# A change to a kernel

A Trainium2 kernel in raw Bass. Each change is traced through the code before it is run; then its result is given, and at the end why.

## The inputs

From the reference program:

~~~python
D_MODEL = 1024
BATCH = 1
SEQ = 1024
DEPTH = 1
DEC_BATCH = 1
DEC_SEQ = 32
PAST_LEN = 512
CHUNK = 64
D_PLE = 256
D_MIX = D_MODEL
D_A = D_MIX // 4
H_A = 4
GMLP_CHUNK = 128
D_B = D_MIX // 4
CONV_W = 3
D_C = D_MIX // 2
H_C = 4
DV_C = D_C // H_C
DK_C = DV_C // 2
GATE_RANK = 16
GATE_TAU = 16.0
D_FF = 2816
EPS = 1e-6
SPLIT_SIZES = (D_A, D_A, D_B, D_B, D_B, H_C * DK_C, H_C * DK_C, D_C, D_C, GATE_RANK)
P_TOT = sum(SPLIT_SIZES)
SPLIT_IDX = tuple(int(s) for s in np.cumsum(SPLIT_SIZES)[:-1])
kernel_name = "hybrid_streaming_gmlp_conv_gla_step"
_drawn_inputs = setup_inputs
def setup_inputs(seed: int = 0) -> dict:
    key = jax.random.key(seed)
    ks = jax.random.split(key, 32)
    def nrm(k, shape, scale=1.0):
        return jax.random.normal(k, shape, jnp.float32) * scale
    def gain(k, shape):
        return 1.0 + 0.05 * jax.random.normal(k, shape, jnp.float32)
    return {
        "x_prompt": nrm(ks[0], (BATCH, SEQ, D_MODEL)),
        "x_sample": nrm(ks[1], (DEC_BATCH, DEC_SEQ, D_MODEL)),
        "p_prompt": nrm(ks[2], (DEPTH, BATCH, SEQ, D_PLE)),
        "p_sample": nrm(ks[3], (DEPTH, DEC_BATCH, DEC_SEQ, D_PLE)),
        "state_conv": nrm(ks[4], (DEPTH, DEC_BATCH, CONV_W - 1, D_B)),
        "state_gla": nrm(ks[5], (DEPTH, DEC_BATCH, H_C, DK_C, DV_C), 0.5),
        "norm_ffn1": gain(ks[6], (DEPTH, D_MODEL)),
        "w_ffn1_gate": nrm(ks[7], (DEPTH, D_MODEL, D_FF), D_MODEL ** -0.5),
        "w_ffn1_up": nrm(ks[8], (DEPTH, D_MODEL, D_FF), D_MODEL ** -0.5),
        "w_ffn1_down": nrm(ks[9], (DEPTH, D_FF, D_MODEL), D_FF ** -0.5),
        "norm_mix": gain(ks[10], (DEPTH, D_MODEL)),
        "w_in": nrm(ks[11], (DEPTH, D_MODEL, P_TOT), D_MODEL ** -0.5),
        "w_s": nrm(ks[12], (DEPTH, H_A, GMLP_CHUNK, GMLP_CHUNK), GMLP_CHUNK ** -0.5),
        "b_s": 1.0 + 0.01 * jax.random.normal(ks[13], (DEPTH, H_A, GMLP_CHUNK), jnp.float32),
        "conv_w": nrm(ks[14], (DEPTH, CONV_W, D_B), CONV_W ** -0.5),
        "w_gate2": nrm(ks[15], (DEPTH, GATE_RANK, H_C * DK_C), GATE_RANK ** -0.5),
        "b_gate2": nrm(ks[16], (DEPTH, H_C * DK_C), 0.1),
        "gla_norm": gain(ks[17], (DEPTH, D_C)),
        "w_o": nrm(ks[18], (DEPTH, D_MIX, D_MODEL), D_MIX ** -0.5),
        "norm_ffn2": gain(ks[19], (DEPTH, D_MODEL)),
        "w_ffn2_gate": nrm(ks[20], (DEPTH, D_MODEL, D_FF), D_MODEL ** -0.5),
        "w_ffn2_up": nrm(ks[21], (DEPTH, D_MODEL, D_FF), D_MODEL ** -0.5),
        "w_ffn2_down": nrm(ks[22], (DEPTH, D_FF, D_MODEL), D_FF ** -0.5),
        "norm_ple": gain(ks[23], (DEPTH, D_MODEL)),
        "w_ple_gate": nrm(ks[24], (DEPTH, D_MODEL, D_MODEL), D_MODEL ** -0.5),
        "w_ple_proj": nrm(ks[25], (DEPTH, D_PLE, D_MODEL), D_PLE ** -0.5),
        "final_norm": gain(ks[26], (D_MODEL,)),
    }
def setup_inputs(seed=0):
    import zlib
    import numpy as np
    out = dict(_drawn_inputs(seed))
    spreads = {}
    factors = {'b_s': 8.0, 'gla_norm': 3.966, 'norm_ffn2': 3.879, 'norm_ple': 8.0}
    for name, (base, spread) in spreads.items():
        noise = np.random.default_rng([zlib.crc32(name.encode()), seed]).standard_normal(out[name].shape)
        drawn = base * np.exp(spread * noise) if base else spread * noise
        out[name] = __import__('jax').numpy.asarray(drawn.astype(out[name].dtype))
    for name, factor in factors.items():
        out[name] = (out[name] * factor).astype(out[name].dtype)
    return out
~~~

## The kernel

This version passes the check below. Parts that the changes do not touch are left out, as marked.

~~~python
from contextlib import ExitStack
import concourse.bass as bass
from concourse import mybir
P = 128
F32 = mybir.dt.float32
F32R = mybir.dt.float32r
ALU = mybir.AluOpType
ACT = mybir.ActivationFunctionType
def hybrid_trunk(nc, a, o):
    (y_prompt, y_sample, conv_prompt, gla_prompt, conv_sample, gla_sample, v_sample) = o
    depth, batch, seq, d_ple = a["p_prompt"].shape
    _, dec_batch, dec, d = a["x_sample"].shape[0:1] + a["x_sample"].shape[0:1] + a["x_sample"].shape[1:]
    assert depth == 1 and batch == 1 and dec_batch == 1
    ff = a["w_ffn1_gate"].shape[2]
    T = seq + dec
    KT = d // P
    FT = ff // P
    NB = 3
    TB = T // NB
    assert TB * NB == T and TB <= 512 and FT % 2 == 0
    NTILE = seq // P
    heads, dk, dv = a["state_gla"].shape[2:]
    L = 64
    NPAIR = heads // 2
# ... lines 25 to 33 left out
    STEP = 6
    SET_A, SET_B = 0, 1
# ... lines 36 to 61 left out
    u_va = [take_unit(g) for g in g_va]
# ... lines 63 to 68 left out
    u_r = u_big[NTILE:] + [take_unit(g) for g in g_r[1:]]
# ... lines 70 to 74 left out
    FIN_TILES = [range(0, TB // P), range(TB // P, 2 * TB // P), range(2 * TB // P, NTILE + 1)]
    u_ple = [take_unit(g) for g in g_gate]
    TILE_ENDS = [-(-(b + 1) * TB // P) for b in range(NB)]
# ... lines 78 to 89 left out
        s, count = done[n - 2 + STEP]
        return s, count - STEP + STEP * i
    ctx = ExitStack()
    with ctx:
        base = (nc.sbuf_base + 63) // 64 * 64
        top = [base]
        def at(name, shape, dt=F32, offset=None):
            n = 4
            for s in shape[1:]:
                n *= s
            if offset is None:
                offset = top[0]
                top[0] += (n + 31) // 32 * 32
            return nc.alloc_sbuf_tensor_at(name, shape, dt, offset=offset)
# ... lines 104 to 111 left out
        acc = at("acc", [P, T])
        ident = at("ident", [P, P])
        ones = at("ones", [P, P])
        rows = at("rows", [P, P])
# ... lines 116 to 123 stand in the diff
        tg = at("tg", [P, T])
        sg = at("sg", [P, T])
        sr = at("sr", [P, T])
# ... lines 127 to 138 left out
        diag = sq[:, 0, :]
        top[0] = phase
        mix = at("mix", [P, 12, T])
        K_, KE, V_, VA, Q_ = 0, 2, 4, 8, 10
        st_a = at("st_a", [P, 10, P])
# ... lines 144 to 149 left out
        bias = at("bias", [P, NPAIR, P])
# ... lines 151 to 162 left out
        reset = acc
        flat = mix[:].rearrange("p a b -> p (a b)")
# ... lines 165 to 171 stand in the diff
        ps = ctx.enter_context(nc.psum_tensor("ps", [P, 8, 512], F32))
        SETS = (0, 3)
        x_dram = nc.dram_tensor("x_spill", [P, KT, T], F32).ap()
        def sem(name):
            return ctx.enter_context(nc.semaphore(name))
# ... lines 177 to 188 left out
        cols_set = sem("cols_set")
# ... lines 190 to 192 left out
        x_sq = sem("x_sq")
        xh_used = sem("xh_used")
        xg_hi = sem("xg_hi")
# ... lines 196 to 202 stand in the diff
        r_full = sem("r_full")
        r_set = sem("r_set")
# ... lines 205 to 251 left out
        ya_set = sem("ya_set")
# ... lines 253 to 263 stand in the diff
        y_lo = sem("y_lo")
# ... lines 265 to 272 left out
        ple_set = sem("ple_set")
        x_added = sem("x_added")
        gf_in = sem("gf_in")
        last_gate = sem("last_gate")
        last_proj = sem("last_proj")
        last_scaled = sem("last_scaled")
        last_sig = sem("last_sig")
        last_ple = sem("last_ple")
        last_added = sem("last_added")
        fin_full = sem("fin_full")
        fin_sq = sem("fin_sq")
        fin_root = sem("fin_root")
        fin_inv = sem("fin_inv")
# ... lines 286 to 298 left out
        def y_of(k):
            return mix[:, (VA, VA + 1, Q_, Q_ + 1, V_, V_ + 1, V_ + 2, V_ + 3)[k], :]
# ... lines 301 to 309 stand in the diff
        def wait_copied(eng, n):
            by_act = sum(t < n for t in BY_ACT)
            if n > by_act:
                eng.wait_ge(xt_dve, n - by_act)
            if by_act:
                eng.wait_ge(xt_act, by_act)
        def fin_ps(t):
            b = (6, 0, 2)[t % 3]
            return ps[:, b:b + 2, :]
        def fin_row(t):
            return slice(0, P) if t < NTILE else slice(P - dec, P)
# ... lines 321 to 340 left out
        def _(sp):
# ... lines 342 to 385 left out
            load(u_gl, column_tile(a["w_in"], slice(COL_GL, COL_GL + rank)),
                 dst=wst[u_gl % 2][:, :, 0:rank])
# ... lines 388 to 390 left out
            for i, c in enumerate(tiles):
                load(u_va[0] + i, column_tile(a["w_in"], slice(c * P, c * P + P)))
                if i == 0:
                    for j in range(KT):
                        s, use = ffn1.down(j)
# ... lines 396 to 402 stand in the diff
                        sp.dma_start(bias[64 * (h % 2):64 * (h % 2) + 64, h // 2, :],
                                     a["b_s"][0, h:h + 1, :].broadcast_to([64, P])).then_inc(mix_in, 16)
# ... lines 405 to 408 left out
                    sp.dma_start(ws_in[:], a["w_s"][0].rearrange("h i j -> i h j")).then_inc(ws_landed, 16)
            sp.wait_ge(s0_set, NTILE)
            sp.wait_ge(s1_set, NTILE + 1)
            sp.wait_ge(va_n_set, NTILE + 1)
# ... lines 413 to 455 left out
        def _(pool):
# ... lines 457 to 467 left out
            def ffn_pairs(before):
                def pair(i):
                    n = before + i
                    first = isinstance(n, int) and n == 0
# ... lines 472 to 476 left out
            pool.memset(ones[:], 1.0).then_inc(ones_set, 1)
            pool.memset(eps[:], EPS).then_inc(ones_set, 1)
            pool.memset(ident[:], 0.0).then_inc(ones_set, 1)
# ... lines 480 to 482 left out
            pool.wait_ge(w_hi, 1)
# ... lines 484 to 490 stand in the diff
                        ).then_inc(reset_set, 1)
# ... lines 492 to 530 left out
            for c in range(2):
                pool.memset(zp[:, c, 0:2], 0.0)
                first = row_of["state_conv"] + c
# ... lines 534 to 536 left out
                pool.tensor_tensor(zp[:, c, seq + 4:ZW], late[:, 2 + c, seq:T], late[:, 4 + c, seq:T],
                                   ALU.mult).then_inc(z_set, 1)
# ... lines 539 to 543 left out
            def y_b(c):
                pool.wait_ge(conv_acc, 2 * c + 2)
                pool.tensor_tensor(mix[:, Q_ + c, 0:seq], cacc[:, 0:seq], late[:, c, 0:seq], ALU.mult)
                pool.tensor_tensor(mix[:, Q_ + c, seq:T], cacc[:, seq + 2:T + 2], late[:, c, seq:T],
# ... lines 548 to 554 stand in the diff
            y_b(0)
# ... lines 556 to 562 left out
            for j in range(KT - 1):
                pool.wait_ge(ple_set, j + 1)
                pool.tensor_tensor(x[:, j, :], x[:, j, :], h32[:], ALU.add).then_inc(x_added, 1)
        @block.scalar
        def _(act):
            def split_hi(n, i=0, width=P):
                b = n % 2
                act.wait_ge(w_landed[b], 16 * (n // 2 + 1 + STEP // 2 * i))
                wait_used(act, n, i)
                act.activation(wh[b][:, :, 0:width], wst[b][:, :, 0:width], ACT.Copy).then_inc(w_hi, 1)
            def x_square(t):
                w = P if t < NTILE else dec
                src = xin[:, t, :] if t < NTILE else xin_s[0:dec, :]
                act.wait_ge(x_in[t], 16)
                if t > 0:
                    act.wait_ge(x_sq, t)
                act.activation(sg[0:w, 0:d], src, ACT.Square, accum_out=ss[0:w, t:t + 1]).then_inc(x_sq, 1)
            def x_hi(norm, j):
# ... lines 581 to 609 stand in the diff
                    act.wait_ge(g_silu_r, k)
# ... lines 611 to 614 left out
            def ffn(f, before, norm, extra=None):
                def pair(i, first=False, last=False):
                    n = f.unit
# ... lines 618 to 626 stand in the diff
                    if not first:
                        split_hi(n + 2, i)
# ... lines 629 to 645 left out
            def p_copies():
                for g in range(NROUND):
                    act.wait_ge(p_full, g + 1)
# ... lines 649 to 655 stand in the diff
# ... lines 656 to 658 left out
                copied = TILE_ENDS[blk]
                if blk == 0:
                    split_hi(ffn1.unit)
                    act.wait_ge(cols_set, 1)
                wait_copied(act, copied)
# ... lines 664 to 672 stand in the diff
                pair(i)
            pair(PAIRS - 1, last=True)
# ... lines 675 to 681 stand in the diff
                s, use = g_z[c]
                act.wait_ge(full[s], use + 1)
                act.activation(mix[:, KE + c, :].rearrange("p (b n) -> p b n", b=NB), banks(s), ACT.Abs,
                               bias=cols[:, row_of["b_gate2"] + c:row_of["b_gate2"] + c + 1]
                               ).then_inc(z_abs, 1)
            for c in range(NPAIR):
                act.wait_ge(z_abs, c + 1)
                act.activation(mix[:, KE + c, :], mix[:, KE + c, :], ACT.Exp, scale=-1.0).then_inc(z_exp, 1)
# ... lines 690 to 702 left out
            def mixers(p, e, w=P):
                t = 2 * p + e
                first = isinstance(t, int) and t == 0
# ... lines 706 to 724 left out
                act.activation(ln[0:w, 8:9], ln[0:w, 7:8], ACT.Sqrt, bias=eps[0:w]).then_inc(ln_root, 1)
                act.wait_ge(o_full, t + 1)
                act.activation(mix[:, V_:V_ + heads, bass.ds(t * P, w)],
                               ps[:, 6, :].rearrange("p (h i) -> p h i", h=heads)[:, :, 0:w], ACT.Copy
                               ).then_inc(o_set, 1)
# ... lines 730 to 745 stand in the diff
                    act.wait_ge(yb_set, c)
                tap = row_of["conv_w"] + c
                act.activation(cacc, zp[:, c, 0:ZW - 2], ACT.Copy, scale=cols[:, tap:tap + 1]
                               ).then_inc(conv_begun, 1)
# ... lines 750 to 753 left out
            def y_part(k):
                if k < KT - 1:
                    act.wait_ge(xh_used, k + 1)
                else:
                    act.wait_ge(full[g_r[3][0]], g_r[3][1] + 1)
                if k < 2:
                    act.wait_ge(ya_set, k + 1)
                elif k < 4:
                    act.wait_ge(yb_set, k - 1)
                else:
                    act.wait_ge(yc_set, k - 3)
                act.activation(xh[:, k, :], y_of(k), ACT.Copy).then_inc(y_hi, 1)
# ... lines 766 to 780 stand in the diff
# ... lines 781 to 808 left out
            for j in range(KT):
                if j == 0:
# ... lines 811 to 818 stand in the diff
                        act.wait_ge(ple_set, j)
                    act.activation(sg[:], tg[:], ACT.Sigmoid).then_inc(gate_sig, 1)
            def last_sigmoid(blk):
                cs = slice(blk * TB, blk * TB + TB)
                if blk == 0:
# ... lines 824 to 846 stand in the diff
# ... lines 847 to 851 left out
            def x_lo(norm, j):
# ... lines 853 to 872 stand in the diff
                    k = before + i
                    nh = (1 + NB) * k
# ... lines 875 to 885 left out
# ... lines 886 to 892 stand in the diff
                    dve.wait_ge(full[SET_B], at_step(f.b + 1, i))
# ... lines 894 to 900 left out
                    for blk in range(NB):
                        cs = slice(blk * TB, blk * TB + TB)
                        if blk < NB - 1:
                            dve.wait_ge(up_block, (NB - 1) * k + blk + 1)
# ... lines 905 to 928 left out
            for blk in range(NB):
# ... lines 930 to 937 left out
                copied = TILE_ENDS[blk]
# ... lines 939 to 958 left out
            def keep(use, slot):
                src = result(use)
                dve.tensor_tensor(blocks(mix[:, slot, :]), src, blocks(r[:]), ALU.mult
                                  ).then_inc(free[use[0]], 1)
# ... lines 963 to 969 stand in the diff
# ... lines 970 to 975 left out
            dve.tensor_copy(ws_t[:], ps[:, 6, :].rearrange("p (h i) -> p h i", h=heads)).then_inc(ws_set, 1)
# ... lines 977 to 1020 left out
            def mixers(p, e, w=P):
# ... lines 1022 to 1076 left out
                if not sample:
# ... lines 1078 to 1086 left out
                    dve.tensor_tensor(blocks(late[:, bass.ds(t, 1), :].rearrange("p a n -> p (a n)")),
                                      banks(SET_A), blocks(r[:]), ALU.mult).then_inc(free[SET_A], 1)
# ... lines 1089 to 1092 left out
            def scale_r(h):
# ... lines 1094 to 1096 left out
                else:
# ... lines 1098 to 1123 stand in the diff
                    if m > 1:
                        dve.wait_ge(conv_acc, 2 * c + m - 1)
                    tap = row_of["conv_w"] + 2 * m + c
                    dve.scalar_tensor_tensor(cacc, zp[:, c, m:m + ZW - 2], cols[:, tap:tap + 1], cacc,
                                             ALU.mult, ALU.add).then_inc(conv_acc, 1)
            def y_part(k):
                dve.wait_ge(y_hi, k + 1)
# ... lines 1131 to 1155 stand in the diff
            y_part(KT - 1)
# ... lines 1157 to 1180 left out
            for j in range(KT):
                if j == 0:
                    finish_norm(3)
# ... lines 1184 to 1190 stand in the diff
                if j > 0:
                    dve.wait_ge(gate_sig, j)
                dve.tensor_tensor(blocks(tg[:]), src, blocks(r[:]), ALU.mult).then_inc(free[SET_A], 1)
# ... lines 1194 to 1197 left out
                dve.tensor_tensor(blocks(h32[:]), src, blocks(sg[:]), ALU.mult).then_inc(ple_set, 1)
# ... lines 1199 to 1205 left out
            def last_tile_added(blk):
# ... lines 1207 to 1211 left out
                dve.tensor_tensor(h32[:, cs], ps[:, 2 * blk + 1, 0:TB], sg[:, cs], ALU.mult
                                  ).then_inc(last_ple, 1)
# ... lines 1214 to 1223 stand in the diff
                dve.scalar_tensor_tensor(y_out(t)[rs].rearrange("p (b n) -> p b n", b=2), fin_ps(t)[rs],
                                         ricol[rs, t:t + 1], g_final[rs].rearrange("p (b n) -> p b n", b=2),
                                         ALU.mult, ALU.mult).then_inc(fin_set, 1)
            for blk in range(NB):
                last_gate_scaled(blk)
                last_tile_added(blk)
# ... lines 1230 to 1237 stand in the diff
            def mm(out, w_, x_, start, stop, skip=False):
# ... lines 1239 to 1253 left out
            def project(n, s, i=0, ready=None, hooks={}, by_block=None, tell_used=False):
                pe.wait_ge(w_lo, at_step(n + 1, i))
                b = n % 2
                def tile(k, blks):
                    return three_passes(lambda blk: ps[:, SETS[s] + blk, 0:TB], wh[b][:, k, :],
                                        wl[b][:, k, :], xh[:, k, :], xl[:, k, :], blks, k == 0, k == KT - 1)
                if by_block is not None:
                    for blk in range(NB):
                        for k in range(KT):
                            last = tile(k, (blk,))
                        last.then_inc(up_block if blk < NB - 1 else full[s], 1)
                    return
                for k in range(KT):
                    if ready is not None:
                        pe.wait_ge(ready[0], ready[1] + k + 1)
                    last = tile(k, range(NB))
                    if k == KT - 1:
                        last.then_inc(full[s], 1)
                    elif tell_used:
# ... lines 1273 to 1301 stand in the diff
                    nh = (1 + NB) * k
                    n = f.unit
# ... lines 1304 to 1315 stand in the diff
                    project(n + 3, SET_B, i, by_block=True)
                    for j in range(KT):
# ... lines 1318 to 1320 left out
                        if j == 1:
                            pe.wait_ge(h_set, nh + 1 + NB)
# ... lines 1323 to 1337 left out
                        else:
                            last_mm = down(1, range(NB))
                        last_mm.then_inc(full[s], 1)
# ... lines 1341 to 1346 stand in the diff
                w = P if t < NTILE else dec
                src = xin[:, t, :] if t < NTILE else xin_s[0:dec, :]
                for j in range(KT):
                    last = pe.transpose(x_ps(t)[:, j, 0:w], src[:, j * P:j * P + P], ident[0:w, 0:w])
                last.then_inc(xt_full, 1)
            def rows_as_columns(n):
                pe.transpose(ps[:, 7, 0:n], rows[0:n, :], ident[0:n, 0:n]).then_inc(rows_t, 1)
# ... lines 1354 to 1359 left out
            rows_as_columns(KT)
# ... lines 1361 to 1367 stand in the diff
                    if (blk, k) in beside:
# ... lines 1369 to 1381 stand in the diff
            with pe.Fori(1, PAIRS - 1) as i:
                pair(i)
            pair(PAIRS - 1, last=True)
            def project_rank(n, s):
                pe.wait_ge(w_lo, n + 1)
                for k in range(KT):
# ... lines 1388 to 1395 left out
                    if k == 6:
                        norm_sums(1)
# ... lines 1398 to 1408 stand in the diff
            pe.wait_ge(mix_in, 16 * 8)
# ... lines 1410 to 1422 left out
            def mixers(p, e, w=P):
                t = 2 * p + e
                first = isinstance(t, int) and t == 0
# ... lines 1426 to 1503 left out
            over_token_tiles(pe, mixers)
# ... lines 1505 to 1525 stand in the diff
                wait_free(*g_r[h])
# ... lines 1527 to 1546 left out
            def ple_proj(j, blks, bank):
                for c in range(2):
# ... lines 1549 to 1561 stand in the diff
                    pe.wait_ge(wp_lo, 1)
# ... lines 1563 to 1570 stand in the diff
                t0 = t * P if t < NTILE else T - P
                for j in range(KT):
                    last = pe.transpose(fin_ps(t)[:, j // 4, j % 4 * P:j % 4 * P + P], x[:, j, t0:t0 + P],
# ... lines 1574 to 1593 stand in the diff
                out_tile(t)
# ... lines 1595 to 1599 left out
def kernel(**inputs):
# ... lines 1601 to 1609 left out
    depth, _, seq, _ = inputs["p_prompt"].shape
    d = inputs["x_prompt"].shape[2]
    _, batch, dec, _ = inputs["p_sample"].shape
    heads, dk, dv = inputs["state_gla"].shape[2:]
# ... lines 1614 to 1621 left out
~~~

## The check

Each version is built for the chip and then run in the instruction-level simulator with its race detector on. The run must end, and the outputs must be finite and agree with the reference within bounds. A version can fail by a data race, a semaphore race, a deadlock, NaN or inf, wrong values, a read of memory that it has not written, or a refusal by the build. The simulator fills memory that was never written with NaN and refuses most reads of bytes that still belong to an earlier tile.

## Change 1, to the kernel above

~~~diff
--- before.py
+++ after.py
@@ -116,8 +116,8 @@
         cols = at("cols", [P, 48])
         eps = at("eps", [P, 1])
         ss = at("ss", [P, 9])
-        rcol = at("rcol", [P, 4 * 9])
-        ricol = at("ricol", [P, 4 * 9])
+        rcol = at("rcol", [P, 9])
+        ricol = at("ricol", [P, 9])
         phase = top[0]
         hh = at("hh", [P, 2, T], F32R)
         hl = at("hl", [P, 2, T], F32R)
@@ -165,7 +165,7 @@
         ZW = T + 4
         zp = flat[:, 0:2 * ZW].rearrange("p (c t) -> p c t", c=2)
         cacc = flat[:, 2 * ZW:3 * ZW - 2]
-        diag_o = st_a[:].rearrange("p a b -> p (a b)")[:, 0:T]
+        o_den = st_a[:].rearrange("p a b -> p (a b)")[:, 0:T]
         r_gate = at("r_gate", [P, T], offset=ke_n.manual_sbuf_range[0])
         osq = acc
         assert ke_n.manual_sbuf_range[0] + T * 4 <= a_t.manual_sbuf_range[1] and 3 * ZW <= 4 * T
@@ -196,7 +196,9 @@
         xg_lo = sem("xg_lo")
         sq_set = sem("sq_set")
         sq_added = sem("sq_added")
-        rs_cols = sem("rs_cols")
+        sums_full = sem("sums_full")
+        roots_set = sem("roots_set")
+        r_inverse = sem("r_inverse")
         rms_set = sem("rms_set")
         inv_set = sem("inv_set")
         diag_set = sem("diag_set")
@@ -253,11 +255,9 @@
         yb_set = sem("yb_set")
         yc_set = sem("yc_set")
         osq_set = sem("osq_set")
-        os_cols = sem("os_cols")
-        orms_set = sem("orms_set")
+        osums_full = sem("osums_full")
+        oroots_set = sem("oroots_set")
         oinv_set = sem("oinv_set")
-        odiag_set = sem("odiag_set")
-        or_full = sem("or_full")
         o_normed = sem("o_normed")
         r_silu = sem("r_silu")
         y_hi = sem("y_hi")
@@ -301,9 +301,11 @@
         g_final = pnat[:].rearrange("p a b -> p (a b)")[:, 0:d]
         def y_out(t):
             return (sq if t % 4 < 2 else p_t)[:, t % 2, 0:d]
-        X_BANKS = [(3, 5, 1)[t % 3] if t < TILE_ENDS[1] else (3, 5)[t % 2] for t in range(NTILE + 1)]
+        X_BANKS = [(3, 5, 1)[t % 3] if t < TILE_ENDS[1] else (3, 5)[t % 2] for t in range(NTILE)] + [7]
         def x_ps(t):
             b = X_BANKS[t]
+            if t == NTILE:
+                return ps[:, b, 0:KT * dec].rearrange("p (j n) -> p j n", n=dec)
             return ps[:, b:b + 2, :].rearrange("p b (j n) -> p (b j) n", n=P)
         def rows_of(t):
             return slice(t * P, min(t * P + P, T))
@@ -396,7 +398,7 @@
                         sp.wait_ge(free[s], released[s][use])
                         sp.dma_start(x_dram[:, j, :], x[:, j, :]).then_inc(spilled, 16)
                 if i == 1:
-                    sp.wait_ge(rs_cols, 1)
+                    sp.wait_ge(sums_full, 2)
                     for m in range(2):
                         sp.dma_start(w2[m * rank:m * rank + rank, :], a["w_gate2"][0]).then_inc(mix_in, 16)
                     for h in range(heads):
@@ -484,7 +486,7 @@
             pool.tensor_tensor(wl[0][:], wst[0][:], wh[0][:].bitcast(F32), ALU.subtract).then_inc(w_lo, 1)
             ffn_pairs(0)
             add_squares(1)
-            pool.wait_ge(rs_cols, 1)
+            pool.wait_ge(sums_full, 2)
             pool.memset(reset[:], 1.0).then_inc(reset_set, 1)
             pool.wait_ge(reset_set, 1)
             pool.memset(reset[:].rearrange("p (b n) -> p b n", n=dec)[:, 0:T // dec:L // dec, 0:1], 0.0
@@ -548,7 +550,7 @@
                                    ALU.mult).then_inc(yb_set, 1)
             def y_c(h):
                 pool.wait_ge(r_silu, h + 1)
-                pool.wait_ge(o_normed, 2 * h + 2)
+                pool.wait_ge(o_normed, h + 1)
                 pool.tensor_tensor(mix[:, V_ + h, :], mix[:, V_ + h, :], r_gate[:], ALU.mult
                                    ).then_inc(yc_set, 1)
             y_a(0)
@@ -581,29 +583,33 @@
                 act.activation(xh[:, j, :], x[:, j, :], ACT.Copy, scale=gain(norm, j)).then_inc(xg_hi, 1)
             def square(norm, j):
                 if j == 0 and norm > 1:
-                    act.wait_ge(rs_cols, norm - 1)
+                    act.wait_ge(sums_full, 2 * (norm - 1))
                 if j > 2:
                     act.wait_ge(sq_added, (KT - 1) * (norm - 1) + j - 2)
                 act.activation(acc[:] if j == 0 else sq[:, j % 2, :], x[:, j, :], ACT.Square
                                ).then_inc(sq_set, 1)
-            def norm_roots(norm):
-                if norm == 0:
-                    for t in range(TILE_ENDS[1] - 1, NTILE + 1):
-                        x_square(t)
-                    act.wait_ge(x_sq, NTILE + 1)
-                    sums_ = ss
-                else:
-                    act.wait_ge(rs_cols, norm)
-                    sums_ = ps[:, 6, :]
-                act.activation(rcol[:, 0:NTILE], sums_[:, 0:NTILE], ACT.Sqrt, bias=eps[:], scale=1.0 / d)
-                act.activation(rcol[0:dec, NTILE:NTILE + 1], sums_[0:dec, NTILE:NTILE + 1], ACT.Sqrt,
+            def first_roots():
+                for t in range(TILE_ENDS[0] + 1, NTILE + 1):
+                    x_square(t)
+                act.wait_ge(x_sq, NTILE + 1)
+                act.activation(rcol[:, 0:NTILE], ss[:, 0:NTILE], ACT.Sqrt, bias=eps[:], scale=1.0 / d)
+                act.activation(rcol[0:dec, NTILE:NTILE + 1], ss[0:dec, NTILE:NTILE + 1], ACT.Sqrt,
                                bias=eps[0:dec], scale=1.0 / d).then_inc(rms_set, 1)
-            def norm_copies(norm):
-                act.wait_ge(r_full, 2 * norm + 1)
+            def first_copies():
+                act.wait_ge(r_full, 1)
                 act.activation(r[:, 0:seq].rearrange("p (b n) -> p b n", b=2), ps[:, 6:8, :], ACT.Copy
                                ).then_inc(r_set, 1)
-                act.wait_ge(r_full, 2 * norm + 2)
+                act.wait_ge(r_full, 2)
                 act.activation(r[:, seq:T], ps[:, 6, 0:dec], ACT.Copy).then_inc(r_set, 1)
+            def roots(dst, count, n, full_, signal):
+                act.wait_ge(full_, count + 1)
+                act.activation(dst[:, 0:seq].rearrange("p (b n) -> p b n", b=2), ps[:, 6:8, :], ACT.Sqrt,
+                               bias=eps[:], scale=1.0 / n).then_inc(signal, 1)
+                act.wait_ge(full_, count + 2)
+                act.activation(dst[:, seq:T], ps[:, 6, 0:dec], ACT.Sqrt, bias=eps[:], scale=1.0 / n
+                               ).then_inc(signal, 1)
+            def norm_roots(norm):
+                roots(r, 2 * (norm - 1), d, sums_full, roots_set)
             def silu(f, q, i, k):
                 act.wait_ge(free[SET_A], at_step(released[SET_A][f.a + q], i))
                 if not (isinstance(k, int) and k == 0):
@@ -618,9 +624,13 @@
                     k = before + i
                     split_hi(n + 1, i)
                     if first:
-                        norm_roots(norm)
-                        split_hi(n + 2, i)
-                        norm_copies(norm)
+                        if norm == 0:
+                            first_roots()
+                            split_hi(n + 2, i)
+                            first_copies()
+                        else:
+                            norm_roots(norm)
+                            split_hi(n + 2, i)
                     if last and extra:
                         extra()
                     silu(f, 0, i, 2 * k)
@@ -649,7 +659,9 @@
                     w = min(4 * P, T - 4 * P * g)
                     act.activation(p_t[:, :, 4 * P * g:4 * P * g + w], ps[:, 6:8, 0:w], ACT.Copy
                                    ).then_inc(p_copied, 1)
-            copied = squared = 0
+            for t in range(TILE_ENDS[0]):
+                x_square(t)
+            copied, squared = 0, TILE_ENDS[0]
             for blk in range(NB):
                 for t in range(copied, TILE_ENDS[blk]):
                     if t in BY_ACT:
@@ -664,9 +676,8 @@
                 cs = slice(blk * TB, blk * TB + TB)
                 for j in range(KT):
                     act.activation(xh[:, j, cs], x[:, j, cs], ACT.Copy, scale=gain(0, j)).then_inc(xg_hi, 1)
-                for t in range(squared, TILE_ENDS[blk] - 1 if blk < NB - 1 else squared):
-                    x_square(t)
-                    squared = t + 1
+                if blk == 1:
+                    x_square(squared)
             pair = ffn(ffn1, 0, 0)
             pair(0, first=True)
             with act.Fori(1, PAIRS - 1) as i:
@@ -675,7 +686,6 @@
             split_hi(u_va[0])
             norm_roots(1)
             split_hi(u_va[1])
-            norm_copies(1)
             split_hi(u_qkv[0])
             split_hi(u_qkv[1])
             for c in range(NPAIR):
@@ -730,16 +740,12 @@
             over_token_tiles(act, mixers)
             def o_square(h):
                 if h > 0:
-                    act.wait_ge(os_cols, h)
+                    act.wait_ge(osums_full, 2 * h)
                 act.activation(osq[:], mix[:, V_ + h, :], ACT.Square).then_inc(osq_set, 1)
-            def o_roots():
-                act.wait_ge(os_cols, heads)
-                by_head = [t.rearrange("p (h t) -> p h t", h=heads)
-                           for t in (rcol[:], ps[:, 6, 0:heads * (NTILE + 1)])]
-                act.activation(by_head[0][:, :, 0:NTILE], by_head[1][:, :, 0:NTILE], ACT.Sqrt,
-                               bias=eps[:], scale=1.0 / dv)
-                act.activation(by_head[0][0:dec, :, NTILE], by_head[1][0:dec, :, NTILE], ACT.Sqrt,
-                               bias=eps[0:dec], scale=1.0 / dv).then_inc(orms_set, 1)
+            def o_roots(h):
+                if h > 0:
+                    act.wait_ge(o_normed, h)
+                roots(o_den, 2 * h, dv, osums_full, oroots_set)
             def conv_first(c):
                 act.wait_ge(z_set, c + 1)
                 if c > 0:
@@ -766,15 +772,18 @@
             act.wait_ge(o_set, NTILE + 1)
             act.wait_ge(g_cum, 2)
             o_square(0)
+            o_roots(0)
             o_square(1)
             conv_first(0)
             split_hi(u_r[2])
+            o_roots(1)
             o_square(2)
+            o_roots(2)
             o_square(3)
-            o_roots()
+            conv_first(1)
+            split_hi(u_r[3])
+            o_roots(3)
             gate_silu(0)
-            split_hi(u_r[3])
-            conv_first(1)
             gate_silu(1)
             split_hi(u_wo[0])
             y_part(0)
@@ -811,8 +820,6 @@
                     norm_roots(3)
                 if j < KT - 1:
                     split_hi(u_ple[j + 1])
-                if j == 0:
-                    norm_copies(3)
                 if j < KT - 1:
                     act.wait_ge(free[SET_A], released[SET_A][g_gate[j][1]])
                     if j > 0:
@@ -824,23 +831,30 @@
                     act.wait_ge(ple_set, KT - 1)
                 act.wait_ge(last_scaled, blk + 1)
                 act.activation(sg[:, cs], tg[:, cs], ACT.Sigmoid).then_inc(last_sig, 1)
-            def token_rms(t):
+            def token_square(t):
                 rs = fin_row(t)
                 act.wait_ge(fin_full, t + 1)
                 if t > 0:
-                    act.wait_ge(fin_inv, t)
-                act.activation(sr[rs, 0:d], fin_ps(t)[rs], ACT.Square, accum_out=rcol[rs, 0:1]
+                    act.wait_ge(fin_sq, t)
+                act.activation(sr[rs, 0:d], fin_ps(t)[rs], ACT.Square, accum_out=ss[rs, t:t + 1]
                                ).then_inc(fin_sq, 1)
+            def token_root(t):
+                rs = fin_row(t)
                 act.wait_ge(fin_sq, t + 1)
-                act.activation(rcol[rs, 1:2], rcol[rs, 0:1], ACT.Sqrt, bias=eps[rs], scale=1.0 / d
+                act.activation(rcol[rs, t:t + 1], ss[rs, t:t + 1], ACT.Sqrt, bias=eps[rs], scale=1.0 / d
                                ).then_inc(fin_root, 1)
             last_sigmoid(0)
             last_sigmoid(1)
             for t in FIN_TILES[0]:
-                token_rms(t)
+                token_square(t)
+            for t in FIN_TILES[0]:
+                token_root(t)
+            token_square(FIN_TILES[1][0])
             last_sigmoid(2)
-            for t in [*FIN_TILES[1], *FIN_TILES[2]]:
-                token_rms(t)
+            token_root(FIN_TILES[1][0])
+            for t in [*FIN_TILES[1][1:], *FIN_TILES[2]]:
+                token_square(t)
+                token_root(t)
         @block.vector
         def _(dve):
             def split_lo(n, i=0, width=P):
@@ -853,20 +867,26 @@
                 dve.wait_ge(xg_hi, xg_before(norm) + j + 1)
                 dve.scalar_tensor_tensor(xl[:, j, :], x[:, j, :], gain(norm, j), xh[:, j, :].bitcast(F32),
                                          ALU.mult, ALU.subtract).then_inc(xg_lo, 1)
-            def on_diagonals(dg, n_set, h=0):
-                c0 = h * (NTILE + 1)
-                dve.tensor_tensor(dg[:, 0:seq].rearrange("p (t n) -> p t n", n=P),
-                                  ident[:].unsqueeze(1).broadcast_to([P, NTILE, P]),
-                                  ricol[:, c0:c0 + NTILE].unsqueeze(2).broadcast_to([P, NTILE, P]), ALU.mult)
-                dve.tensor_scalar(dg[0:dec, seq:T], ident[0:dec, 0:dec],
-                                  ricol[0:dec, c0 + NTILE:c0 + NTILE + 1], None, ALU.mult).then_inc(n_set, 1)
             def finish_norm(norm):
-                dve.wait_ge(rms_set, norm + 1)
+                if norm > 0:
+                    dve.wait_ge(roots_set, 2 * norm)
+                    dve.reciprocal(r[:], r[:]).then_inc(r_inverse, 1)
+                    return
+                dve.wait_ge(rms_set, 1)
                 dve.reciprocal(ricol[:, 0:NTILE], rcol[:, 0:NTILE])
                 dve.reciprocal(ricol[0:dec, NTILE:NTILE + 1], rcol[0:dec, NTILE:NTILE + 1]
                                ).then_inc(inv_set, 1)
-                dve.wait_ge(inv_set, norm + 1)
-                on_diagonals(diag, diag_set)
+                dve.wait_ge(inv_set, 1)
+                dve.tensor_tensor(diag[:, 0:seq].rearrange("p (t n) -> p t n", n=P),
+                                  ident[:].unsqueeze(1).broadcast_to([P, NTILE, P]),
+                                  ricol[:, 0:NTILE].unsqueeze(2).broadcast_to([P, NTILE, P]), ALU.mult)
+                dve.tensor_scalar(diag[0:dec, seq:T], ident[0:dec, 0:dec], ricol[0:dec, NTILE:NTILE + 1],
+                                  None, ALU.mult).then_inc(diag_set, 1)
+            def wait_r(norm):
+                if norm > 0:
+                    dve.wait_ge(r_inverse, norm)
+                else:
+                    dve.wait_ge(r_set, 2)
             def ffn(f, before, norm):
                 def pair(i, first=False, last=False):
                     n = f.unit
@@ -886,7 +906,7 @@
                     if first:
                         finish_norm(norm)
                         split_lo(n + 2, i)
-                        dve.wait_ge(r_set, 2 * norm + 2)
+                        wait_r(norm)
                     scale_gate(0)
                     if not first:
                         split_lo(n + 2, i)
@@ -963,7 +983,7 @@
             split_lo(u_va[0])
             finish_norm(1)
             split_lo(u_va[1])
-            dve.wait_ge(r_set, 4)
+            wait_r(1)
             s, use = g_gl
             dve.wait_ge(full[s], use + 1)
             dve.tensor_tensor(blocks(gl), banks(s)[0:2 * rank], blocks(r[0:2 * rank]), ALU.mult
@@ -1098,26 +1118,13 @@
                     dve.wait_ge(o_full, NTILE + 1)
                 dve.tensor_tensor(blocks(r_gate[:]), src, blocks(r[:]), ALU.mult
                                   ).then_inc(free[g_r[h][0]], 1)
-            def o_invert():
-                dve.wait_ge(orms_set, 1)
-                by_head = [t[:].rearrange("p (h t) -> p h t", h=heads) for t in (ricol, rcol)]
-                dve.reciprocal(by_head[0][:, :, 0:NTILE], by_head[1][:, :, 0:NTILE])
-                dve.reciprocal(by_head[0][0:dec, :, NTILE], by_head[1][0:dec, :, NTILE]
-                               ).then_inc(oinv_set, 1)
-                dve.wait_ge(oinv_set, 1)
-            def o_diagonals(h):
-                if h > 0:
-                    dve.wait_ge(or_full, 2 * h)
-                on_diagonals(diag_o, odiag_set, h)
             def o_norm(h):
                 g = cols[:, row_of["gla_norm"] + h:row_of["gla_norm"] + h + 1]
-                dve.wait_ge(or_full, 2 * h + 1)
-                o_ = mix[:, V_ + h, 0:seq].rearrange("p (b n) -> p b n", b=2)
-                dve.scalar_tensor_tensor(o_, ps[:, 6:8, :], g, o_, ALU.mult, ALU.mult).then_inc(o_normed, 1)
-                dve.wait_ge(or_full, 2 * h + 2)
-                o_ = mix[:, V_ + h, seq:T]
-                dve.scalar_tensor_tensor(o_, ps[:, 6, 0:dec], g, o_, ALU.mult, ALU.mult
-                                         ).then_inc(o_normed, 1)
+                dve.wait_ge(oroots_set, 2 * h + 2)
+                dve.reciprocal(o_den, o_den).then_inc(oinv_set, 1)
+                dve.wait_ge(oinv_set, h + 1)
+                o_ = mix[:, V_ + h, :]
+                dve.scalar_tensor_tensor(o_, o_den, g, o_, ALU.mult, ALU.mult).then_inc(o_normed, 1)
             def conv(c):
                 dve.wait_ge(conv_begun, c + 1)
                 for m in range(1, 3):
@@ -1131,25 +1138,18 @@
                 dve.tensor_tensor(xl[:, k, :], y_of(k), xh[:, k, :].bitcast(F32), ALU.subtract
                                   ).then_inc(y_lo, 1)
             scale_r(0)
+            o_norm(0)
             conv(0)
             split_lo(u_r[2])
-            o_invert()
-            o_diagonals(0)
+            o_norm(1)
+            o_norm(2)
+            conv(1)
             split_lo(u_r[3])
-            conv(1)
-            o_norm(0)
-            o_diagonals(1)
+            o_norm(3)
             scale_r(1)
-            o_norm(1)
-            o_diagonals(2)
             scale_r(2)
             split_lo(u_wo[0])
-            o_norm(2)
-            o_diagonals(3)
-            for k in range(4):
-                y_part(k)
-            o_norm(3)
-            for k in range(4, KT - 1):
+            for k in range(KT - 1):
                 y_part(k)
             split_lo(u_wo[1])
             scale_r(3)
@@ -1184,7 +1184,7 @@
                 if j < KT - 1:
                     split_lo(u_ple[j + 1])
                 if j == 0:
-                    dve.wait_ge(r_set, 8)
+                    wait_r(3)
                 if j == KT - 1:
                     continue
                 src = result(g_gate[j])
@@ -1214,10 +1214,12 @@
                 dve.wait_ge(last_ple, blk + 1)
                 dve.tensor_tensor(x[:, KT - 1, cs], x[:, KT - 1, cs], h32[:, cs], ALU.add
                                   ).then_inc(last_added, 1)
+            def y_inverse(t):
+                rs = fin_row(t)
+                dve.wait_ge(fin_root, t + 1)
+                dve.reciprocal(ricol[rs, t:t + 1], rcol[rs, t:t + 1]).then_inc(fin_inv, 1)
             def y_rows(t):
                 rs = fin_row(t)
-                dve.wait_ge(fin_root, t + 1)
-                dve.reciprocal(ricol[rs, t:t + 1], rcol[rs, 1:2]).then_inc(fin_inv, 1)
                 dve.wait_ge(fin_inv, t + 1)
                 if t > 3:
                     dve.wait_ge(outs[t % 4], 16 * (t // 4))
@@ -1230,8 +1232,13 @@
                 if blk == 1:
                     dve.wait_ge(gf_in, 16)
                     for t in FIN_TILES[0]:
+                        y_inverse(t)
+                    for t in FIN_TILES[0]:
                         y_rows(t)
+            y_inverse(FIN_TILES[1][0])
             for t in [*FIN_TILES[1], *FIN_TILES[2]]:
+                if t < NTILE:
+                    y_inverse(t + 1)
                 y_rows(t)
         @block.tensor
         def _(pe):
@@ -1273,29 +1280,27 @@
                         last.then_inc(xh_used, 1)
                     if k in hooks:
                         hooks[k]()
-            def sums(column_sums, rows_sem, rows_val, signal, c0=0):
-                pe.wait_ge(rows_sem, rows_val)
-                for t in range(NTILE + 1):
-                    w = P if t < NTILE else dec
-                    last = pe.matmul(ps[0:w, 6, c0 + t:c0 + t + 1], column_sums[:, t * P:t * P + w], ones[:, 0:1],
+            def sums(column_sums, signal):
+                for m in range(2):
+                    last = pe.matmul(ps[:, 6 + m, :], ones[:], column_sums[:, m * 512:m * 512 + 512],
                                      start=True, stop=True)
                 last.then_inc(signal, 1)
-            def spread(dg, signal):
-                for m in range(2):
-                    last = pe.matmul(ps[:, 6 + m, :], ones[:], dg[:, m * 512:m * 512 + 512],
-                                     start=True, stop=True)
-                last.then_inc(signal, 1)
-            def spread_sample(dg, signal):
-                pe.matmul(ps[:, 6, 0:dec], ones[0:dec, :], dg[0:dec, seq:T], start=True, stop=True
+            def sums_sample(column_sums, signal):
+                pe.matmul(ps[:, 6, 0:dec], ones[:], column_sums[:, seq:T], start=True, stop=True
                           ).then_inc(signal, 1)
             def norm_sums(norm):
-                sums(acc, sq_added, (KT - 1) * norm, rs_cols)
-            def norm_spread(norm):
-                pe.wait_ge(diag_set, norm + 1)
-                spread(diag, r_full)
-            def norm_spread_sample(norm):
-                pe.wait_ge(r_set, 2 * norm + 1)
-                spread_sample(diag, r_full)
+                pe.wait_ge(sq_added, (KT - 1) * norm)
+                sums(acc, sums_full)
+            def norm_sums_sample(norm):
+                pe.wait_ge(roots_set, 2 * norm - 1)
+                sums_sample(acc, sums_full)
+            def first_spread():
+                pe.wait_ge(diag_set, 1)
+                sums(diag, r_full)
+            def first_spread_sample():
+                pe.wait_ge(r_set, 1)
+                pe.matmul(ps[:, 6, 0:dec], ones[0:dec, :], diag[0:dec, seq:T], start=True, stop=True
+                          ).then_inc(r_full, 1)
             def ffn(f, before, norm, last_hooks={}):
                 def pair(i, first=False, last=False):
                     k = before + i
@@ -1304,12 +1309,11 @@
                     if not (first and norm == 0):
                         wait_free(SET_A, f.a, i)
                         project(n, SET_A, i, (xg_lo, xg_before(norm)) if first else None,
-                                {6: lambda: norm_sums(norm)} if first else last_hooks if last else {})
+                                {4: lambda: norm_sums(norm), 6: lambda: norm_sums_sample(norm)}
+                                if first else last_hooks if last else {})
                     wait_free(SET_B, f.b, i)
-                    at_k = (5, 7) if norm == 0 else (2, 5)
                     project(n + 1, SET_B, i, None,
-                            {at_k[0]: lambda: norm_spread(norm), at_k[1]: lambda: norm_spread_sample(norm)}
-                            if first else {})
+                            {5: first_spread, 6: first_spread_sample} if first and norm == 0 else {})
                     wait_free(SET_A, f.a + 1, i)
                     project(n + 2, SET_A, i)
                     pe.wait_ge(h_set, nh + 1)
@@ -1341,6 +1345,8 @@
                 return pair
             def x_tile(t):
                 pe.wait_ge(x_in[t], 16)
+                if t == NTILE:
+                    pe.wait_ge(cols_set, 1)
                 earlier = [u for u in range(t) if X_BANKS[u] == X_BANKS[t]]
                 if earlier:
                     wait_copied(pe, earlier[-1] + 1)
@@ -1361,7 +1367,7 @@
             for t in range(1, TILE_ENDS[1] - 1):
                 x_tile(t)
             pe.wait_ge(w_lo, 1)
-            beside = {(0, 3): TILE_ENDS[1] - 1, (1, 2): TILE_ENDS[1], (1, 5): TILE_ENDS[1] + 1}
+            beside = {(0, 3): TILE_ENDS[1] - 1, (1, 2): TILE_ENDS[1], (1, 4): TILE_ENDS[1] + 1, (1, 6): NTILE}
             for blk in range(NB):
                 for k in range(KT):
                     pe.wait_ge(xg_lo, KT * blk + k + 1)
@@ -1369,13 +1375,10 @@
                         x_tile(beside[blk, k])
                     last = three_passes(lambda blk: ps[:, blk, 0:TB], wh[0][:, k, :], wl[0][:, k, :],
                                         xh[:, k, :], xl[:, k, :], (blk,), k == 0, k == KT - 1)
-                if blk == 1:
-                    x_tile(NTILE)
             last.then_inc(full[SET_A], 1)
             pe.wait_ge(small_in, 16 * (len(ROWS) - 1))
-            pe.wait_ge(cols_set, 1)
+            wait_copied(pe, NTILE + 1)
             rows_as_columns(n_rows)
-            wait_copied(pe, NTILE + 1)
             pe.wait_ge(cols_set, 2)
             pair = ffn(ffn1, 0, 0)
             pair(0, first=True)
@@ -1398,11 +1401,11 @@
             wait_free(*g_gl)
             project_rank(u_gl, SET_A)
             wait_free(*g_va[0])
-            project(u_va[0], SET_B, hooks={1: lambda: norm_spread(1), 4: lambda: norm_spread_sample(1)})
+            project(u_va[0], SET_B, hooks={1: lambda: norm_sums_sample(1)})
             wait_free(*g_va[1])
             project(u_va[1], SET_A)
             pe.wait_ge(ws_masked, 1)
-            pe.wait_ge(r_set, 4)
+            pe.wait_ge(roots_set, 2)
             for h in range(heads):
                 last = pe.transpose(ps[:, 6, h * P:h * P + P], ws_in[:, h, :], ident[:])
             last.then_inc(ws_full, 1)
@@ -1505,21 +1508,17 @@
             def o_sums(h):
                 if h == 0:
                     pe.wait_ge(o_set, NTILE + 1)
-                sums(osq, osq_set, h + 1, os_cols, h * (NTILE + 1))
-            def o_spread(h):
-                pe.wait_ge(odiag_set, h + 1)
-                if h > 0:
-                    pe.wait_ge(o_normed, 2 * h)
-                spread(diag_o, or_full)
-            def o_spread_sample(h):
-                pe.wait_ge(o_normed, 2 * h + 1)
-                spread_sample(diag_o, or_full)
-            r_hooks = [{1: lambda: o_sums(0), 2: lambda: o_sums(1), 4: lambda: o_sums(2),
-                        5: lambda: o_sums(3)},
-                       {0: lambda: o_spread(0), 2: lambda: o_spread_sample(0),
-                        4: lambda: o_spread(1), 6: lambda: o_spread_sample(1)},
-                       {0: lambda: o_spread(2), 2: lambda: o_spread_sample(2),
-                        4: lambda: o_spread(3), 6: lambda: o_spread_sample(3)}]
+                else:
+                    pe.wait_ge(oroots_set, 2 * h)
+                pe.wait_ge(osq_set, h + 1)
+                sums(osq, osums_full)
+            def o_sums_sample(h):
+                pe.wait_ge(oroots_set, 2 * h + 1)
+                sums_sample(osq, osums_full)
+            r_hooks = [{0: lambda: o_sums(0), 1: lambda: o_sums_sample(0),
+                        3: lambda: o_sums(1), 4: lambda: o_sums_sample(1),
+                        6: lambda: o_sums(2), 7: lambda: o_sums_sample(2)},
+                       {0: lambda: o_sums(3), 1: lambda: o_sums_sample(3)}, {}]
             for done_with_bank in (gm_set, va_n_set, a_bounded):
                 pe.wait_ge(done_with_bank, NTILE + 1)
             for h in range(1, heads):
@@ -1549,13 +1548,11 @@
                     last = three_passes(lambda blk: ps[:, bank(blk), 0:TB],
                                         wph[:, c, j * P:j * P + P], wpl[:, c, j * P:j * P + P],
                                         hh[:, c, :], hl[:, c, :], blks, c == 0, c == 1)
-                    if j == 0 and c == 0:
-                        norm_spread(3)
                 return last
             for j in range(KT - 1):
                 wait_free(*g_gate[j])
                 project(u_ple[j], SET_A, 0, (xg_lo, xg_before(3)) if j == 0 else None,
-                        {5: lambda: norm_sums(3)} if j == 0 else {})
+                        {5: lambda: norm_sums(3), 7: lambda: norm_sums_sample(3)} if j == 0 else {})
                 if j == 0:
                     wait_free(*g_proj[0])
                     pe.wait_ge(p_lo, 2)
@@ -1563,8 +1560,6 @@
                 else:
                     pe.wait_ge(ple_set, j)
                 ple_proj(j, range(NB), lambda blk: SETS[SET_B] + blk).then_inc(full[SET_B], 1)
-                if j == 0:
-                    norm_spread_sample(3)
             def out_tile(t):
                 if t > 2:
                     pe.wait_ge(fin_set, t - 2)
@@ -1574,20 +1569,23 @@
                                         ident[:])
                 last.then_inc(fin_full, 1)
             wait_free(*g_gate[KT - 1])
-            pe.wait_ge(ple_set, KT - 1)
             n = u_ple[KT - 1]
             pe.wait_ge(w_lo, n + 1)
             for blk in range(NB):
                 for k in range(KT):
+                    if blk == NB - 1 and k == KT // 2:
+                        out_tile(FIN_TILES[1][0])
                     last = three_passes(lambda blk: ps[:, 2 * blk, 0:TB], wh[n % 2][:, k, :], wl[n % 2][:, k, :],
                                         xh[:, k, :], xl[:, k, :], (blk,), k == 0, k == KT - 1)
                 last.then_inc(last_gate, 1)
+                if blk == 0:
+                    pe.wait_ge(ple_set, KT - 1)
                 ple_proj(KT - 1, (blk,), lambda blk: 2 * blk + 1).then_inc(last_proj, 1)
                 if blk > 0:
                     if blk == 1:
                         pe.wait_ge(x_added, KT - 1)
                     pe.wait_ge(last_added, blk)
-                    for t in FIN_TILES[blk - 1]:
+                    for t in FIN_TILES[blk - 1][blk - 1:]:
                         out_tile(t)
             pe.wait_ge(last_added, NB)
             for t in FIN_TILES[NB - 1]:
~~~

### Trace

1. Hunks in diff order.
 - `rcol`, `ricol`: 36 columns become 9.
 - `diag_o` is renamed `o_den`, same bytes over `st_a`.
 - Semaphores: `rs_cols` gives way to `sums_full`, `roots_set`, `r_inverse`; the `os_cols` family to `osums_full`, `oroots_set`.
 - `X_BANKS`: tile 8 alone in bank 7, 256 columns.
 - SP and Pool: `rs_cols` 1 becomes `sums_full` 2; `y_c` waits `o_normed` h+1.
 - ACT: `first_roots`, `first_copies`, `roots` from banks 6:8 into `r` or `o_den`; `x_square` calls move; `o_roots` per head; `token_rms` splits into square and root.
 - DVE: in-place reciprocals, `wait_r`, new `o_norm`, `y_inverse`.
 - PE: `sums` with `ones[:]` stationary, new hooks, `x_tile(8)` earlier, the `ple_set` wait moved, `out_tile(FIN_TILES[1][0])` moved into the last gate block.

2. Sizes: seq 1024, dec 32, T 1056, TB 352, NTILE 8. `TILE_ENDS` is 3, 6, 9. `FIN_TILES` is [0,1], [2,3,4], [5..8].

3. Shrunk columns: `token_root` writes `rcol[rs, t:t+1]` with t up to 8, so 9 columns suffice. `ss` also has 9. Closed.

4. Are all squares taken once? The first loop gives tiles 0, 1, 2; at `blk == 1` `x_square(squared)` gives 3; `first_roots` runs from `TILE_ENDS[0] + 1` = 4 to 8. Nine increments meet `act.wait_ge(x_sq, NTILE + 1)`. Complete.

5. Does `x_tile(8)` collide in bank 7? `rows_as_columns(KT)` writes it earlier, and `pe.wait_ge(cols_set, 1)` guards the reuse. Afterwards `wait_copied(pe, NTILE + 1)` now precedes `rows_as_columns(n_rows)`. Tiles 6 and 7 use banks 3 and 5; their earlier users are 3 and 4, covered by `wait_copied(pe, earlier[-1] + 1)`. It closes.

6. New norm sums: `pe.matmul(ps[:, 6 + m, :], ones[:], column_sums[...])` contracts 128 partitions and leaves the column sum on every partition, 512 fp32 per bank. The sample's 32 columns go to bank 6 after `roots_set` reaches 2·norm−1, that is after the ACT read of banks 6:8. For norm 1 the values are 1 and 2, for norm 2 they are 3 and 4, for norm 3 they are 5 and 6. `finish_norm` waits 2·norm, then `dve.reciprocal(r[:], r[:])`, signalling `r_inverse`; `wait_r` waits for it, as the Trainium skill's Vector engine page requires of a same-engine read after write. `acc` is next overwritten after `sums_full` 2·(norm−1), both increments. It closes.

7. Head chain: `o_sums(0)`, its sample, then `o_sums(1)` waits `oroots_set` 2 and `osq_set` 2. `o_square(1)` waits `osums_full` 2. ACT `o_roots(1)` waits `o_normed` 1, from `o_norm(0)`, which waits `oroots_set` 2. For h=3: `osums_full` 7 and 8 come from the hooks of `g_r[3-1]`, at k 0 and 1; ACT reaches `o_roots(3)` after `conv_first(1)`, whose `yb_set` wait needs Pool's `y_b(0)` and DVE's `conv(0)`, both earlier. `split_hi(u_r[3])` needs the project of `u_r[1]` done, whose hooks ask only for heads 0 to 2. No cycle appears. Who last read `st_a` before ACT writes `o_den` is among lines left out; no verdict rests there.

8. Moved `ple_set` wait: block 0's gate writes bank 0, guarded by `wait_free(*g_gate[KT - 1])`. Bank 1 is also of set A. Banks 3 to 5 belong to set B and are first touched in block 1, after `pe.wait_ge(ple_set, KT - 1)`. It closes.

9. ACT's tail: tiles 0 and 1 squared, both rooted, then `token_square(2)` before `last_sigmoid(2)`. `token_square(2)` waits `fin_full` 3, so PE must issue `out_tile(2)` without needing `last_sigmoid(2)`; it stands before `last_gate` 3. No deadlock. DVE's `y_inverse(2)` precedes the loop, and `y_inverse(t + 1)` stops at 8.

10. PE's tail by hand. Block 0: gate into bank 0, projection into bank 1. Block 1: gate into `2 * blk` = bank 2, `last_gate` to 2, projection into bank 3, `last_proj` to 2; then `x_added` 7, `last_added` 1, `out_tile(0)` into banks 6:8 and `out_tile(1)` into 0:2. Block 2: gate into bank 4, k = 0 to 3; at k = 4, `out_tile(FIN_TILES[1][0])`, which is `out_tile(2)`.

11. What does `out_tile(2)` touch? `fin_ps(2)` takes b = (6, 0, 2)[2] = 2, so banks 2 and 3. It reads `x[:, j, 256:384]`, including j = 7. Its only guard is `if t > 2: pe.wait_ge(fin_set, t - 2)`, false for 2.

12. Who uses those bytes? `last_tile_added(1)` reads `ps[:, 2 * blk + 1, 0:TB]`, bank 3, then adds `h32` into `x[:, KT - 1, 352:704]` and raises `last_added` to 2. Columns 352 to 383 of tile 2 are in that range, and bank 3 holds the projection being consumed.

13. Does any wait order this? The only `last_added` wait PE has passed is `pe.wait_ge(last_added, blk)` with blk = 1. The value 2 is asked for after block 2's gate and projection, ahead of tiles 3 and 4 only. Between block 1's `last_proj` and tile 2 PE executes the `x_added` wait (other columns' tiles), `last_added` 1, and matmuls without printed waits. Neither proves that DVE's block 1 work is done. Before the change tile 2 came after `last_added` 2. ACT's sigmoid for block 1 must also run between DVE's scale and its multiply, so time passing is no guard.

14. Consequence: PE's write of banks 2:4 is unordered with DVE's reads, and its read of `x[:, 7, 352:384]` unordered with DVE's write. The Trainium skill's PSUM page says two engines on one bank and quadrant must be kept apart by a semaphore; the chip does not arbitrate.

15. Weighing: norm sums, head chain and counts hold on the printed lines. The missing order before `out_tile(2)` exists on every schedule, and the detector should report it; wrong values would be secondary. Forecast: a data race on banks 2 and 3 and on the last tile of `x`.

Verdict before the run: it fails with a data race (chance of passing: 4 in 100).

### Result

The version failed with a data race.

~~~text
PsumBankConflict: PSUM bank conflict (core 0): PE WRITE(ps) and the earlier DVE READ(ps) both use PSUM bank 2, partitions 0-31, and nothing orders them: the earlier instruction is DVE instruction #825 and engine PE is only synchronized with DVE instructions through #824.
Prior Instruction I-2581 : DVE TensorTensor wait:S[last_gate]>=2 out=[dt.float32@tg_70_set+352:[[1056, 128], [1, 352]]] in=[dt.float32@ps_set+1024:[[4096, 128], [1, 352]], dt.float32@r_58_set+352:[[1056, 128], [1, 352]]] op=AluOpType.mult  update:S[last_scaled]++1
Current Instruction I-8664 :  PE Matmult out=[dt.float32@ps_set+1024:[[4096, 128], [1, 128]]] in=[dt.float32@ident_60_set:[[128, 128], [1, 128]], dt.float32@x_49_set+256:[[8448, 128], [1, 128]]] start_tensor_calc=True stop_tensor_calc=True is_transpose=True tile_size=(128, 128) tile_position=(0, 0) 
~~~

## Trying a fix

Steps 11 to 13 found this fault. DVE instruction #825, with `wait:S[last_gate]>=2`, is block 1's scaling read of bank 2; I-8664 is the first transpose of `out_tile(2)`, which reads `x` from column 256. PE is synchronized only through #824; it needs `last_added` 2 first.

~~~diff
--- before.py
+++ after.py
@@ -1575,4 +1575,5 @@
                 for k in range(KT):
                     if blk == NB - 1 and k == KT // 2:
+                        pe.wait_ge(last_added, blk)
                         out_tile(FIN_TILES[1][0])
                     last = three_passes(lambda blk: ps[:, 2 * blk, 0:TB], wh[n % 2][:, k, :], wl[n % 2][:, k, :],
~~~

`last_added` 2 comes after DVE's reads of banks 2 and 3 and its write of `x[:, 7, 352:704]`, so it covers both halves of the race. DVE raises it before `y_inverse(0)`, and it needs only `last_gate` 2, `last_proj` 2 and `last_sigmoid(1)`, none of which waits for tile 2; no cycle appears. Counts are unchanged. What remains is a fault hidden later in the tail or in left-out lines, which seems unlikely. Chance of passing: 91 in 100.

The patched version passed the check.

The pass confirms that `pe.wait_ge(last_added, blk)` before `out_tile(FIN_TILES[1][0])` orders tile 2 after DVE's block 1 work; the patched version was not run on a chip. The patch cures the fault and keeps the hoist. It gives up only the overlap of tile 2's transposes, and of block 2's remaining gate matmuls and its projection behind them, with the rest of block 1's DVE work. The call could also stand later in the block, behind the same wait.

## Why change 1 failed

Before the change, tile 2 ran after `last_added` had reached 2, and that wait protected its banks and its columns of `x`.

The deciding rule is in the Trainium skill's PSUM page: two engines on one bank and quadrant need a semaphore. By that page a chip does not arbitrate: an overlap raises `PSUM_COLLISION`, and the colliding reads mostly return wrong data. Whether the timing on a chip produces such an overlap was not tested.

The trace in hindsight. Steps 11 to 13 decided it, and they hold.

The message names a reader of bank 2, the gate scaling. Step 12 quoted only the bank 3 reader and the `x` write, so step 15's "banks 2 and 3" reached bank 2 without its reader, whose body is left out.

The second race, the read of `x[:, 7, 352:384]` against block 1's add, is not in the message. The added wait orders it in the patched version.

The pass of the patched version, simulator only, settles step 7's doubt about who last read `st_a` for that simulator, along with its head-chain count, which leaned on left-out loop bodies.

To carry over. When a tile's PE work is hoisted above a semaphore wait, list the PSUM banks and source columns it touches and find the newest wait still ahead of it that covers the other engine's last access to them. A guard such as `if t > 2` may skip exactly the moved tile.
